# A change to a kernel

A Trainium2 kernel in raw Bass. Each change is traced through the code before it is run; then its result is given, and at the end why.

## The inputs

From the reference program:

~~~python
D_MODEL = 1024
BATCH = 1
SEQ = 512
DEPTH = 2
GRID_W = 64
CTX_LEN = 256
EPS = 1e-6
N_BRANCH = 4
BR_W = 512
CONV_K = 31
RET_HEADS = 4
RET_DIM = BR_W // RET_HEADS
MLSTM_HEADS = 4
MLSTM_DIM = BR_W // MLSTM_HEADS
MLSTM_CONV_K = 3
MLSTM_GATES = 4 * MLSTM_HEADS
ATTN_HEADS = 8
ATTN_KV_HEADS = 2
ATTN_DIM = BR_W // ATTN_HEADS
WINDOW = 128
BLOCK = 128
CHUNK = 128
ROPE_BASE = 10000.0
NEG_INIT = -1e30
PEER_HEADS = 8
PEER_KEYS = 128
PEER_EXPERTS = PEER_KEYS * PEER_KEYS
PEER_QDIM = 256
PEER_TOPK = 16
PEER_TOKENS = 128
CONV_IN = 2 * BR_W
RET_IN = 4 * BR_W
MLSTM_IN = 4 * BR_W + MLSTM_GATES
ATTN_IN = ATTN_HEADS * ATTN_DIM + 2 * ATTN_KV_HEADS * ATTN_DIM
GATE_IN = N_BRANCH * D_MODEL
IN_SPLITS = (CONV_IN, RET_IN, MLSTM_IN, ATTN_IN, GATE_IN)
P_IN = CONV_IN + RET_IN + MLSTM_IN + ATTN_IN + GATE_IN
kernel_name = "hybrid_gated_dit_peer_block"
~~~

The reference program's inputs, by name, type and shape:

~~~text
x: float32 [1, 512, 1024]
c: float32 [1, 1024]
ctx: float32 [1, 256, 1024]
c_ctx: float32 [1024]
mod_w: float32 [2, 1024, 6144]
mod_b: float32 [2, 6144]
norm1_g: float32 [2, 1024]
norm2_g: float32 [2, 1024]
w_in: float32 [2, 1024, 10000]
conv_w: float32 [2, 31, 512]
conv_b: float32 [2, 512]
conv_ln_g: float32 [2, 512]
conv_ln_b: float32 [2, 512]
ret_decay: float32 [2, 2, 4]
mlstm_conv_w: float32 [2, 3, 1024]
mlstm_conv_b: float32 [2, 1024]
mlstm_gate_b: float32 [2, 4, 4]
attn_sink: float32 [2, 8]
w_branch: float32 [2, 4, 512, 1024]
w_out: float32 [2, 1024, 1024]
peer_wq: float32 [2, 1024, 2048]
peer_keys: float32 [2, 2, 128, 128]
peer_u: float32 [2, 16384, 1024]
peer_v: float32 [2, 16384, 1024]
final_g: float32 [1024]
~~~

## The kernel

This version passes the check below. Parts that the changes do not touch are left out, as marked.

~~~python
from contextlib import ExitStack
from typing import NamedTuple
import numpy as np
import concourse.bass as bass
from concourse import mybir
P = 128
D = 1024
KD = D // P
CTX, LAT = 256, 512
TOK = CTX + LAT
NB = TOK // P
CB = CTX // P
DEPTH = 2
GRID_W = 64
BR = 512
BB = BR // P
# ... lines 17 to 23 left out
SLOTS = HEADS * TOPK
FINAL_AFTER = SLOTS + SLOTS // 4
NSCORE = 2 * HEADS * KEYS
# ... lines 27 to 32 left out
W = 256
WIDE = 2 * W
QK = KD // 2
# ... lines 36 to 60 left out
C1, L1 = Pass("c1", 1, 0, CTX, False), Pass("l1", 1, CTX, LAT, True)
PASSES = (C0, L0, C1, L1)
def blocks_of(p):
    return list(range(p.t0 // P, (p.t0 + p.n) // P))
# ... lines 65 to 69 left out
    nb = p.n // P
    return [d for d in range(2) if p.t0 or c != (0 if d == 0 else nb - 1)]
def next_dirs(p, c):
    nb = p.n // P
    return [d for d in range(2) if p.t0 == 0 or c != (nb - 1 if d == 0 else 0)]
def chunk_at(p, d, n):
    nb = p.n // P
# ... lines 77 to 88 left out
    buffer, before = {}, {}
# ... lines 90 to 109 left out
LEAD = 12
CONST = {}
def const_table():
    parts, at = [], 0
# ... lines 114 to 125 left out
        first = (d % (2 * nf)) < nf
# ... lines 127 to 157 left out
WOVEN = ("c0", "l1")
def woven(p):
# ... lines 160 to 168 stand in the diff
        s += [f"ret{h}"] * (h == 0 or not late(p)) + [f"rets{h}"]
    s += ["rows", "mlss0", "mls1", "mlss1", "attn"] + ["conv"] * late(p)
    return s + ([f"{x}{f}" for f in range(len(halves_of(p))) for x in ("merge", "out", "query")] if p.out else [])
STAGES = [("mod", "mod")] + [(s, p.name) for p in PASSES for s in pass_stages(p)] + [("final", "final")]
class Flow:
    def __init__(self, nc, ctx, known):
        self.nc, self.ctx, self.known = nc, ctx, known
        self.sems, self.count, self.marks = {}, {}, {}
# ... lines 177 to 181 left out
    def done(self, ins, sem, step=None, by=1):
        ins.then_inc(self.sem(sem), by)
        self.count[sem] += by
        if step is not None:
            self.marks[step] = (sem, self.count[sem])
        return ins
    def at(self, *step):
        sem, value = self.known[step] if self.known else ("first_building", 1)
        return self.sem(sem), value
    def mark(self, step, sem):
        self.sem(sem)
        self.marks[step] = (sem, self.count[sem])
def alternate(a, b, each=1):
    live = [a, b]
    while live:
        for g in list(live):
            for _ in range(each if g is b else 1):
                try:
                    cost = next(g)
# ... lines 201 to 206 left out
    for cost in a:
# ... lines 208 to 215 left out
def first(g, n):
    for _ in range(n):
        yield next(g)
# ... lines 219 to 225 stand in the diff
        for e in range(4):
            order.append(("quad", g, e))
# ... lines 228 to 232 left out
def late_units(p):
    part, taps = iter([(x, e) for x in merge_parts(p, 0)[0] for e in range(2)]), iter([("taps", h, x) for h in range(2) for x in range(8)])
# ... lines 235 to 238 left out
    order = [("conv", "conv_g", 0), ("conv", "conv_a", 0)] + merged(1) + some(2)
    order += [("conv", "conv_g", 1)] + some(2) + [("conv", "conv_a", 1)] + some(2)
    for _ in range(5):
# ... lines 242 to 245 left out
def merge_parts(p, f):
    every = [(j, i) for j in range(D // WIDE) for i in range(4)]
    if woven(p) and f == 0:
        return [x for x in every if x[1] < 3], [x for x in every if x[1] == 3]
# ... lines 250 to 255 stand in the diff
    return [(0, x) for x in range(4 if p.t0 == 0 else 0, 8)] + [(1, x) for x in range(8)]
def build(nc, ins, out, known):
    ctx = ExitStack()
    with ctx:
        fl = Flow(nc, ctx, known)
        at = fl.at
        SIZE = 53100
        arena = ctx.enter_context(nc.sbuf_tensor("arena", [P, SIZE], F32))
# ... lines 264 to 281 left out
        MA = take(SIZE - top[0])
# ... lines 283 to 312 left out
        def rows4(a, b):
            return a.rearrange("p (b t) -> p b t", b=b)
# ... lines 315 to 333 left out
        def HTk(p):
            return HT[:, 0:KD * p.n].rearrange("p (k t) -> p k t", k=KD)
# ... lines 336 to 342 left out
        def conv_work(p):
            if late(p):
                cp, sg = lay(4 * BB * LAT + KD * W + D, BB * (p.n + TAPS - 1), 2 * p.n)
                return rows4(cp, BB), rows4(sg, 2), rows4(cp[:, 0:BB * p.n], BB), sg[:, 0:p.n]
            if p.t0:
                cp, sg = lay(5 * D, BB * (p.n + TAPS - 1), 2 * p.n)
                sq, rs = lay(5 * D + BB * (p.n + TAPS - 1) + 2 * p.n, BB * p.n, p.n)
                return rows4(cp, BB), rows4(sg, 2), rows4(sq, BB), rs
            cp, sg, sq, rs = lay(MAN - (BB * (p.n + TAPS - 1) + 7 * p.n), BB * (p.n + TAPS - 1), 2 * p.n, BB * p.n, p.n)
            return rows4(cp, BB), rows4(sg, 2), rows4(sq, BB), rs
# ... lines 353 to 383 left out
        def mls_work(p, h=0):
            nb = p.n // P
            base = 3 * BB * LAT if p.out else 0
            if woven(p):
                early = 2 * p.n, 2 * p.n, nb * 2 * E1, nb * 2 * E1, nb * 2 * P, p.n, p.n, p.n, p.n, p.n, KD * P
# ... lines 389 to 410 left out
        def attn_work(p):
# ... lines 412 to 419 left out
            return dict(K=k, Kb=rows4(k, NB), V=rows4(v_, NB), raw=rows4(s_[:, 0:2 * p.n], 2),
                        S=s_.rearrange("p (s g n) -> p s g n", s=2, g=2), PT=pt.rearrange("p (g j i) -> p g j i", g=2, j=5),
                        diag=dg.rearrange("p (s g i) -> p s g i", s=2, g=2))
# ... lines 423 to 428 stand in the diff
            return ga, sc2, sh2, g2
        H2T = HT.rearrange("p (k f t) -> p k f t", k=KD, f=2)[:, :, 0, :]
        def query_pair(n):
            return ACC[:, 2 * n:2 * n + 2, :].rearrange("p k t -> p (k t)") if n < KD // 2 else \
                H2[:, (n - KD // 2) // 2, (n % 2) * WIDE:(n % 2 + 1) * WIDE]
# ... lines 434 to 441 left out
        def peer_work(call):
# ... lines 443 to 450 left out
            return dict(dots=dots, act=ac, w=w_, ws=WSP.rearrange("p (g x) -> p g x", g=4),
                        idxu=[iu.bitcast(U32)[:, x * SLOTS:(x + 1) * SLOTS] for x in range(2)],
                        idxt=[it.bitcast(U32)[:, x * SLOTS:(x + 1) * SLOTS] for x in range(IDX_RING)],
                        gate=[gt[:, x * SLOTS:(x + 1) * SLOTS] for x in range(2)],
# ... lines 455 to 457 left out
                        sif=rows4(sif, 16), cand=cand, cand2=cand2, cv=rows4(cv, HEADS), cif=ci.bitcast(U32),
                        ci=rows4(ci.bitcast(U32), HEADS), cu=i2.bitcast(U32), cf=cf, i1=i1, i2=i2,
                        ce=rows4(ce, HEADS), csum=cs)
# ... lines 461 to 466 stand in the diff
        def plan(name, parts):
# ... lines 468 to 479 left out
        def plan_gate(l, pn, f, j, i):
            plan_wide(("gate", pn, f, j, i), w_in[l], C_GATE + i * D + j * WIDE)
# ... lines 482 to 495 left out
        for p in PASSES:
            l, pn = p.l, p.name
            v = w_view(w_in[l], KD)
# ... lines 499 to 504 stand in the diff
                        plan((tag, pn, h), cols(conv_cols[tag] + h * W))
# ... lines 506 to 527 left out
            for f in range(len(halves_of(p))):
                parts = merge_parts(p, f)
                if late(p) and f == 0:
                    for what, *n in late_units(p):
                        if what == "conv":
                            plan((n[0], pn, n[1]), cols(conv_cols[n[0]] + n[1] * W))
                        if what == "merge":
                            (j, i), e = n
                            (plan_gate if e == 0 else plan_branch)(l, pn, f, j, i)
# ... lines 537 to 543 stand in the diff
                for g in range(HEADS // 2):
                    plan_wide(("wq", pn, f, g), ins["peer_wq"][l], g * WIDE)
        SLOT = {name: n for n, (name, _) in enumerate(PLAN)}
# ... lines 547 to 554 left out
        class Thread:
# ... lines 556 to 564 left out
            def stage(self, s):
                self.finish()
                self.part(s[1])
                n = STAGES.index(s)
                self.stg = s
                for other in ENG if n else ():
                    self.eng.wait_ge(*at("end", other, STAGES[n - 1]))
            def step(self, *step):
                fl.count[self.sem] += 1
                if step:
                    fl.marks[step] = (self.sem, fl.count[self.sem])
                return fl.sem(self.sem), 1
            def latest(self, but=0):
                return fl.sem(self.sem), fl.count[self.sem] - but
        def side_by_side(win, main, side, steps, share, costs=None):
            each = known[("cost", win)] if known else []
            total, past, given = sum(each) or 1.0, 0.0, 0
            for n, cost in enumerate(main):
                if costs is not None:
                    costs.append(cost)
                past += each[n] if each else 0.0
                while given < min(steps, int(steps * past / (total * share))) if each else False:
                    next(side)
                    given += 1
            for _ in range(steps - given):
                next(side)
# ... lines 591 to 593 left out
        def bank_of(name):
            return banks[banks_of[name]]
        @block.tensor
        def _(eng):
            mn, pr = Thread(eng, "tensor"), Thread(eng, "tensor")
            md = Thread(eng, "tensor")
            mm = nc.tensor.matmul
            def turn(dst, src, eye):
                return nc.tensor.transpose(dst, src, eye)
            def bank(name, ring=None):
                if ring is None:
                    x = taken["next"] % taken["banks"]
                    taken["next"] = x + 1
                else:
                    x = BESIDE[ring][taken[ring] % len(BESIDE[ring])]
                    taken[ring] += 1
                banks_of[name] = x
                if x in last_in:
                    eng.wait_ge(*at("read", last_in[x]))
                last_in[x] = name
                return banks[x]
# ... lines 615 to 620 left out
            def weight_wide(name):
                n = SLOT[name]
                eng.wait_ge(*at("loaded", name))
                return WRr[:, n % RING, :].rearrange("p (k n) -> p k n", k=QK)
            def used(name):
                fl.mark(("used", name), mn.sem)
# ... lines 627 to 667 left out
            def mod_group(th, l, g):
                b = bank(("mod", l, g), None if (l, g) in MOD_NOW else "mod")
                for half in range(KD // MOD_K):
# ... lines 671 to 678 left out
                    fl.mark(("used", name), th.sem)
                fl.mark(("full", ("mod", l, g)), th.sem)
# ... lines 681 to 684 left out
            def norm(p):
                mn.stage(("norm", p.name))
                if p is C0:
                    for _ in range(p.n // P + 1):
                        yield 0.1
                    return
                yield from norm_blocks(p, 0, token_parts(p)[0][1] // P)
            def norm_blocks(p, x0, x1):
                _, xn, _ = norm_work()
                for x in range(x0, x1):
                    t = blocks_of(p)[x]
                    for half in range(2):
                        b = bank(("xT", p.name, t, half))
                        eng.wait_ge(*at("xn", p.name, t))
                        for k in range(4):
                            kk = half * 4 + k
                            i = turn(b[:, k * P:(k + 1) * P], xn[:, x % 2, kk * P:(kk + 1) * P], ident)
                        i.then_inc(*mn.step("full", ("xT", p.name, t, half)))
                    yield 2.2
                yield 0.1
            def conv(p):
                mn.stage(("conv", p.name))
                yield from conv_part(p, 0)
            def conv_part(p, part):
                lo, hi = token_parts(p)[part]
                for h in range(2):
                    for tag in ("conv_g", "conv_a"):
                        for m in range(2):
                            w = weight((tag, p.name, h))
                            b = bank((tag, p.name, 2 * h + m, part))
                            for k in range(KD):
                                if k == KD // 2:
                                    yield (hi - lo) / 512 * 3.45
                                i = mm(b[:, 0:hi - lo], w[:, k, m * P:(m + 1) * P], HTk(p)[:, k, lo:hi], start=(k == 0), stop=(k == KD - 1))
                            i.then_inc(*mn.step("full", (tag, p.name, 2 * h + m, part)))
# ... lines 720 to 728 stand in the diff
                for half in range(2):
                    eng.wait_ge(*at("read", ("xT", p.name, blocks_of(p)[-1], half)))
                yield from conv_part(p, 1)
# ... lines 732 to 747 left out
            def conv_end(p):
                _, _, sq, _ = conv_work(p)
                for what, src in (("mean", YS(p, 0)), ("var", sq)):
# ... lines 751 to 754 left out
                    i.then_inc(*mn.step("full", ("conv", what, p.name)))
# ... lines 756 to 949 left out
            def attn_mix(p):
# ... lines 951 to 953 left out
                ring = ("attn" if p.t0 else "attn_c") if woven(p) else None
# ... lines 955 to 976 left out
                    fl.mark(("full", ("as", pn, t, f, 0)), mn.sem)
# ... lines 978 to 1023 left out
                        fl.mark(("probs_back", pn) + seq[x - 1], mn.sem)
                    yield 5.2 if p.t0 else 2.6
# ... lines 1026 to 1053 stand in the diff
                        b = bank(("branch", pn, f, j, i_, q), ring)
                        for m in range(2):
                            for k in range(BB):
                                i = mm(b[:, m * W:(m + 1) * W], w[:, k, (2 * q + m) * P:(2 * q + m + 1) * P], YS(p, i_)[:, k, half],
                                       start=(k == 0), stop=(k == BB - 1))
                        i.then_inc(*mn.step("full", ("branch", pn, f, j, i_, q)))
# ... lines 1060 to 1062 left out
            def outp(p, f):
                mn.stage((f"out{f}", p.name))
                pn = p.name
                def transposed(x, t):
                    for half in range(2):
# ... lines 1068 to 1072 left out
                        i.then_inc(*mn.step("full", ("hT", pn, t, half)))
# ... lines 1074 to 1134 left out
                nc.tensor.transpose(banks[5][:, at_col:at_col + P], src, ident).then_inc(*th.step("full", name))
# ... lines 1136 to 1164 left out
            def mixer(p):
                yield from norm(p)
                yield from normed(p)
# ... lines 1168 to 1205 left out
            costs = []
# ... lines 1207 to 1210 left out
            side, costs = peer(PC0), []
# ... lines 1212 to 1216 left out
            side, costs = peer(PL0), []
            side_by_side("t0", tail(L0, 1), side, ROUTE + SLOTS, 1.0, costs)
            fl.marks[("cost", "t0")] = costs
# ... lines 1220 to 1229 stand in the diff
            pr.part("peer2")
            share_banks(len(banks))
            for _ in rest(L1):
                pass
            share_banks(BANKS)
            side, costs = peer(PL1), []
# ... lines 1236 to 1242 left out
        def _(eng):
# ... lines 1244 to 1251 left out
                v.tensor_tensor(raw, b[:, 0:p.n], const(sin), ALU.mult).then_inc(*mn.step("read", (tag + "_rot", p.name, m)))
# ... lines 1253 to 1286 left out
            def norm(p):
                mn.stage(("norm", p.name))
                l, pn = p.l, p.name
                if p is C0:
                    for x in range(p.n // P):
                        scaled_shifted(p, x)
                        yield 0
                    yield 0
                    return
                if p.t0 == 0:
                    eng.wait_ge(*at("layer", l))
                    for s in range(2):
                        v.scalar_tensor_tensor(SC1[:, s * KD:(s + 1) * KD], SC1[:, s * KD:(s + 1) * KD], 1.0,
                                               par("n1g"), ALU.add, ALU.mult).then_inc(*mn.step())
                    fl.mark(("sc1", l), mn.sem)
                    decays(l)
                yield from norm_blocks(p, 0, token_parts(p)[0][1] // P)
# ... lines 1304 to 1309 left out
            def row_scaled(p, x):
# ... lines 1311 to 1316 left out
                if x >= 2:
                    eng.wait_ge(*at("full", ("xT", pn, t - 2, 1)))
                v.tensor_scalar(xn[:, x % 2, :], norm_rows(p, x), RSB[:, t:t + 1], None, ALU.mult).then_inc(*mn.step("xn", pn, t))
            def scaled_shifted(p, x):
                pn, t, s = p.name, blocks_of(p)[x], 0 if p.t0 else 1
                eng.wait_ge(*at("full", ("xT", pn, t, 1)))
                b = bank_of(("xT", pn, t, 1))
                for k in range(4):
                    kk = 4 + k
                    v.tensor_scalar(HTk(p)[:, kk, x * P:(x + 1) * P], b[:, k * P:(k + 1) * P],
                                    SC1[:, s * KD + kk:s * KD + kk + 1], SH1[:, s * KD + kk:s * KD + kk + 1],
                                    ALU.mult, ALU.add).then_inc(*mn.step("read", ("xT", pn, t, 1)))
            def norm_blocks(p, x0, x1):
                for x in range(x0, x1 + 1):
                    if x < x1:
                        row_scaled(p, x)
                    if x > x0:
                        scaled_shifted(p, x - 1)
                    yield 0
            def conv(p):
                mn.stage(("conv", p.name))
# ... lines 1338 to 1346 stand in the diff
                yield from convolved(p)
            def conv_part(p, part):
                pn, (lo, hi) = p.name, token_parts(p)[part]
                cp, sg, _, _ = conv_work(p)
                o = TAPS // 2
                for h in range(2):
                    for tag in ("conv_g", "conv_a"):
                        for m in range(2):
                            yield 0
                            if tag == "conv_a":
                                eng.wait_ge(*at("conv_sg", pn, h, m, part))
                                eng.wait_ge(*at("full", (tag, pn, 2 * h + m, part)))
                                b = bank_of((tag, pn, 2 * h + m, part))
                                v.tensor_tensor(cp[:, 2 * h + m, o + lo:o + hi], b[:, 0:hi - lo], sg[:, m, lo:hi], ALU.mult)\
                                    .then_inc(*mn.step("read", (tag, pn, 2 * h + m, part)))
                                fl.mark(("conv_glu", pn, h, part), mn.sem)
                            if h == 1 and tag == "conv_g" and hi == p.n and p is C0:
                                conv_taps(p, 0, m)
                            yield 0
# ... lines 1366 to 1419 left out
                    v.tensor_tensor(y[:, m, :], y[:, m, :], b[:, 0:p.n], ALU.subtract).then_inc(*mn.step("read", ("conv", "mean", pn)))
# ... lines 1421 to 1531 left out
                        fl.mark(("read", ("rB", pn, h, c)), mn.sem)
# ... lines 1533 to 1556 left out
                fl.mark(("used", ("mgate", pn, 0)), mn.sem)
# ... lines 1558 to 1562 left out
                v.tensor_scalar(F_[0:64, :], b[64:128, 0:p.n], GB[64:128, 1:2], None, ALU.add).then_inc(*mn.step("read", ("mgate", pn)))
# ... lines 1564 to 1711 left out
                            fl.mark(("read", ("mAB", pn, h, d, c, x)), mn.sem)
# ... lines 1713 to 1768 left out
            def attn_mix(p):
# ... lines 1770 to 1807 left out
                    v.tensor_reduce(MX[:, c], A["S"][:, x % 2, :, 0:n + 1], AX, ALU.max).then_inc(*mn.step())
# ... lines 1809 to 1819 left out
            def merge(p, f):
                mn.stage((f"merge{f}", p.name))
                yield from merge_part(p, f, merge_parts(p, f)[-1])
# ... lines 1823 to 1835 stand in the diff
                            v.scalar_tensor_tensor(g, g, 1.0, b[:, :], ALU.add, ALU.mult).then_inc(*mn.step("read", ("branch", pn, f, j, i_, q)))
                            eng.wait_ge(*mn.latest())
                            v.tensor_tensor(acc, acc, g, ALU.add).then_inc(*mn.step())
                        fl.mark(("gs_free", pn, f, j, i_, q), mn.sem)
# ... lines 1840 to 1954 left out
                fl.mark(("read", ("idxT", it)), r.sem)
            def gates(r, G, it):
# ... lines 1957 to 1961 left out
                v.tensor_tensor(G["gate"][it % 2].rearrange("p (h k) -> p h k", h=HEADS), G["ce"],
                                G["csum"].unsqueeze(2).to_broadcast([P, HEADS, TOPK]), ALU.mult).then_inc(*r.step())
# ... lines 1964 to 2076 left out
            def mixer(p):
                yield from norm(p)
                yield from normed(p)
# ... lines 2080 to 2120 left out
            for _ in side:
                pass
            pr.part("peer1")
            side = peer(PL0)
# ... lines 2125 to 2132 stand in the diff
            for _ in rest(L1):
                pass
# ... lines 2135 to 2155 left out
        def _(eng):
            mn, pr = Thread(eng, "scalar"), Thread(eng, "scalar")
            act = nc.scalar.activation
            def dma(dst, src, sem, step=None):
                fl.done(eng.dma_start(dst, src), sem, step, by=16)
# ... lines 2161 to 2180 left out
            def norm(p):
                mn.stage(("norm", p.name))
                if p is C0:
                    for x in range(p.n // P):
                        scaled_shifted(p, x)
                        yield 0
                    yield 0
                    return
                if p.t0 == 0:
                    decays(p.l)
                yield from norm_blocks(p, 0, token_parts(p)[0][1] // P)
            def decays(l):
                eng.wait_ge(*at("rabs", l))
                act(T8[1], T8[0], ACT.Exp, scale=-1.0).then_inc(*mn.step())
# ... lines 2195 to 2197 left out
                for d in range(2):
                    act(KDEC[:, 4 * d:4 * d + 4], LG[:, 4 * d:4 * d + 4], ACT.Exp,
                        scale=const("coldown" if d == 0 else "colup")).then_inc(*mn.step())
                    act(QDEC[:, 4 * d:4 * d + 4], LG[:, 4 * d:4 * d + 4], ACT.Exp,
                        scale=const("colup1" if d == 0 else "coldown1")).then_inc(*mn.step())
                act(CDEC, LG, ACT.Exp, scale=float(P)).then_inc(*mn.step())
# ... lines 2204 to 2209 left out
            def scaled_shifted(p, x):
                pn, t, s = p.name, blocks_of(p)[x], 0 if p.t0 else 1
                eng.wait_ge(*at("full", ("xT", pn, t, 0)))
                b = bank_of(("xT", pn, t, 0))
                eng.wait_ge(*at("sc1", p.l))
                for k in range(4):
                    act(HTk(p)[:, k, x * P:(x + 1) * P], b[:, k * P:(k + 1) * P], ACT.Identity,
                        bias=SH1[:, s * KD + k:s * KD + k + 1], scale=SC1[:, s * KD + k:s * KD + k + 1])\
                        .then_inc(*mn.step("read", ("xT", pn, t, 0)))
            def norm_blocks(p, x0, x1):
                for x in range(x0, x1 + 1):
                    if x < x1:
                        row_size(p, x)
                    if x > x0:
                        scaled_shifted(p, x - 1)
                    yield 0
# ... lines 2226 to 2234 stand in the diff
                yield from convolved(p)
            def conv_part(p, part):
                pn, (lo, hi) = p.name, token_parts(p)[part]
                _, sg, _, _ = conv_work(p)
                for h in range(2):
                    for tag in ("conv_g", "conv_a"):
                        for m in range(2):
                            yield 0
                            if tag == "conv_g":
                                if h:
                                    eng.wait_ge(*at("conv_glu", pn, 0, part))
                                eng.wait_ge(*at("full", (tag, pn, 2 * h + m, part)))
                                b = bank_of((tag, pn, 2 * h + m, part))
                                act(sg[:, m, lo:hi], b[:, 0:hi - lo], ACT.Sigmoid).then_inc(*mn.step("conv_sg", pn, h, m, part))
                                fl.mark(("read", (tag, pn, 2 * h + m, part)), mn.sem)
                            yield 0
# ... lines 2251 to 2266 left out
                                fl.mark(("read", (tag, pn, 2 * h + m)), mn.sem)
# ... lines 2268 to 2287 left out
                fl.mark(("read", ("conv", "var", pn)), mn.sem)
# ... lines 2289 to 2293 left out
            def ret(p, h):
# ... lines 2295 to 2297 left out
                for tag in ("rk", "rv", "rq"):
# ... lines 2299 to 2303 left out
                    elif tag == "rk" or p.out:
                        scale = float(P) ** -0.5 if tag == "rk" else 1.0
# ... lines 2306 to 2317 left out
                            fl.mark(("read", (tag, pn, c)), mn.sem)
# ... lines 2319 to 2328 left out
                        fl.mark(("read", ("rg", pn, 2 * h + m)), mn.sem)
# ... lines 2330 to 2352 left out
                        fl.mark(("read", ("rS", pn, h, c)), mn.sem)
# ... lines 2354 to 2370 left out
                        fl.mark(("read", ("rA", pn, h, c)), mn.sem)
# ... lines 2372 to 2380 left out
                        fl.mark(("read", ("ryT", pn, h, c)), mn.sem)
# ... lines 2382 to 2401 left out
            def mls(p, h):
# ... lines 2403 to 2413 left out
                    fl.mark(("read", (tag, pn, c)), mn.sem)
                def gated(tag, m):
# ... lines 2416 to 2438 left out
                        fl.mark(("read", ("mo", pn, 2 * h + m)), mn.sem)
# ... lines 2440 to 2510 left out
                fl.mark(("read", ("ak", pn, 0)), mn.sem)
# ... lines 2512 to 2537 left out
                        fl.mark(("read", ("aq", pn, c)), mn.sem)
# ... lines 2539 to 2544 left out
            def attn_mix(p):
# ... lines 2546 to 2571 left out
                for x in range(len(seq) + 2):
                    if x >= 2:
                        moved(x - 2, *seq[x - 2])
                    if 1 <= x <= len(seq):
# ... lines 2576 to 2578 left out
                        for g in range(AKV):
                            act(A["diag"][:, s, g, :], ident, ACT.Copy, scale=RC[:, 2 * s + g:2 * s + g + 1]).then_inc(*mn.step())
# ... lines 2581 to 2595 left out
                    if p.t0 == 0 and x == len(seq) + 1:
                        eng.wait_ge(*at("attn_kept", p.l))
                        eng.wait_ge(*mn.latest())
                        eng.sem_inc(*mn.step())
                    yield 0
# ... lines 2601 to 2610 stand in the diff
                        if past is not None:
                            eng.wait_ge(*at("gs_free", pn, f, *past, q))
                        eng.wait_ge(*at("full", ("gate", pn, f, j, i_, "pair", q)))
                        b = bank_of(("gate", pn, f, j, i_, "pair", q))
                        act(GS[:, q, :], b[:, :], ACT.Tanh, scale=0.5).then_inc(*mn.step("gsig", pn, f, j, i_, q))
                        fl.mark(("read", ("gate", pn, f, j, i_, "pair", q)), mn.sem)
# ... lines 2617 to 2620 left out
            def outp(p, f):
# ... lines 2622 to 2651 left out
                eng.sem_inc(*mn.step())
# ... lines 2653 to 2672 left out
                    fl.mark(("read", ("score", pn, t, g)), mn.sem)
# ... lines 2674 to 2695 left out
                    fl.mark(("read", ("wT", it)), pr.sem)
# ... lines 2697 to 2752 left out
            def mixer(p):
                yield from norm(p)
                yield from normed(p)
# ... lines 2756 to 2798 left out
            pr.part("peer1")
            side = peer(PL0)
# ... lines 2801 to 2808 stand in the diff
            for _ in rest(L1):
                pass
# ... lines 2811 to 2828 left out
        def _(eng):
            fl.done(nc.gpsimd.memset(EPSC, EPS), "eps_set", ("eps",))
            fl.done(nc.gpsimd.memset(GB, 0.0), "gb_zero", ("gb_zero",))
            def dma(dst, src, sem, step=None):
                fl.done(eng.dma_start(dst, src), sem, step, by=16)
# ... lines 2834 to 2843 left out
            for n in range(len(LATER_PLAN)):
                if n >= LATER_RING:
                    eng.wait_ge(*at("used", LATER_PLAN[n - LATER_RING]))
# ... lines 2847 to 2854 left out
            def gathers(call):
# ... lines 2856 to 2869 left out
                for it in range(call.first, last + 2):
# ... lines 2871 to 2873 left out
                    for n in range(SLOTS):
                        if it == call.first + 1 and call is not PC0 and n == 4:
# ... lines 2876 to 2879 left out
                            eng.sem_inc(fl.sem("gathers_allowed"), 1)
                        if it <= last:
                            gather("u", it, n)
                        if it > call.first:
                            if n == 0:
                                eng.wait_ge(*at("idxt", it - 1))
                                eng.sem_inc(fl.sem("gathers_allowed"), 1)
# ... lines 2887 to 2890 left out
        def _(eng):
            def dma(dst, src, sem, step=None, slow=False):
                fl.done(eng.dma_start(dst, src, allow_slow_non_contiguous=slow), sem, step, by=16)
# ... lines 2894 to 2919 left out
            def rows_in(p):
# ... lines 2921 to 2923 left out
                    eng.wait_ge(*at("end", e, before(p)))
# ... lines 2925 to 2931 stand in the diff
                        eng.wait_ge(*at("xn", p.name, t - 2))
# ... lines 2933 to 2950 left out
            for n, (name, parts) in enumerate(PLAN):
                if n < MODS:
                    if n >= MOD_RING:
                        eng.wait_ge(*at("used", PLAN[n - MOD_RING][0]))
# ... lines 2955 to 2958 left out
                if n >= MODS + RING:
                    eng.wait_ge(*at("used", PLAN[n - RING][0]))
                elif n >= MODS + RING // 2:
                    eng.wait_ge(*at("used", PLAN[0][0]))
                for dst, src in parts:
                    dma(dst(WRr[:, n % RING, :]), src, f"weights_loaded{n % RING}")
# ... lines 2965 to 2970 stand in the diff
                eng.wait_ge(*at("end", e, ("query1", "l1")))
            scores_left("l1", 2)
# ... lines 2973 to 2987 left out
def program(nc, ins, out, known):
    scratch = {"x_rows": nc.dram_tensor("x_rows", (NB, P, D), F32).ap(),
               "h2_rows": nc.dram_tensor("h2_rows", (10, P, D), F32).ap(),
               "score_rows": nc.dram_tensor("score_rows", (10, P, NSCORE), F32).ap(),
# ... lines 2992 to 2997 stand in the diff
    def chan(a):
# ... lines 2999 to 3013 left out
def kernel(**inputs):
# ... lines 3015 to 3018 left out
    for _ in range(2):
        nc = bacc.Bacc("TRN2", target_bir_lowering=False, num_devices=1)
        ins = {k: nc.dram_tensor(f"in_{k}", a.shape, F32, kind="ExternalInput").ap() for k, a in arrays.items()}
# ... lines 3022 to 3025 left out
~~~

## The check

Each version is built for the chip and then run in the instruction-level simulator with its race detector on. The run must end, and the outputs must be finite and agree with the reference within bounds. A version can fail by a data race, a semaphore race, a deadlock, NaN or inf, wrong values, a read of memory that it has not written, or a refusal by the build. The simulator fills memory that was never written with NaN and refuses most reads of bytes that still belong to an earlier tile. The race detector takes semaphore waits and drains, with what follows from them, as order. Queue order serves between TensorE's matmuls and transposes, except in the row-tile case below; on another engine it does not order a compute instruction's write after an earlier compute instruction's read, whatever the distance. It also counts as data races, when nothing orders them, two engines on one PSUM bank and 32-partition quadrant, reads included; two matmuls from different row tiles of one tiling mode into one bank and quadrant; and two Pool instructions in which different Q7 cores both read or both write the same 16 partitions, the cores being counted from each operand's start partition. A wait on an engine's compute instruction covers its earlier compute instructions. Most reads of SBUF or PSUM bytes last written under another tensor's name are refused, padding included.

## Change 1, to the kernel above

~~~diff
--- before.py
+++ after.py
@@ -160,9 +160,12 @@
     return p.name in WOVEN
 def late(p):
     return p.name == "l0"
+def gates_early(p, f):
+    return p.name == "l1" and f == 0
 def pass_stages(p):
     if woven(p):
         s = ["norm", "conv", "ret0", "rets0", "rets1", "mlss0", "mlss1", "attn"]
+        s[1:1] = ["gates"] * gates_early(p, 0)
         return s + [f"{x}{f}" for f in range(len(halves_of(p))) for x in ("merge", "out", "query")]
     s = ["norm"]
     for h in range(2):
@@ -219,7 +222,7 @@
 def units(p):
     nb, rotated = p.n // P, 1 if p.t0 else 0
     return dict(ret=12 + nb + 4 * rotated, scan=2 * nb + 4, mls=13 + nb, rows=2 + ROWS_LATER + nb, attn_in=9 + nb + 5 * rotated,
-                attn_mix=4 * nb + 2, merge=36)
+                attn_mix=4 * nb + 2, merge=12 if gates_early(p, 0) else 36)
 def query_units(p, f):
     order = []
     for g in range(HEADS // 2):
@@ -250,6 +253,8 @@
     if late(p) and f == 0:
         return [x for x in every if x[1]], [x for x in every if x[1] == 0]
     return [every]
+def merge_order(p, f):
+    return [x for part in merge_parts(p, f) for x in part]
 def first_branch(p, f):
     return 1 if late(p) and f == 0 else 0
 def tap_parts(p):
@@ -423,6 +428,12 @@
         ACC, H2, XO = lay(4 * BB * LAT, KD * W, 2 * D, 2 * D)
         ACC, H2, XO = rows4(ACC, KD), rows4(H2, 2), rows4(XO, 2)
         GS = rows4(H2[:, 0, :], 2)
+        GS_RING = rows4(MA[:, 4 * BB * LAT + KD * W:4 * BB * LAT + KD * W + 2 * D], 4)
+        GATES_OUT = rows4(MA[:, 5 * D:7 * D], 4)
+        def gate_slot(p, f, j, i_, q):
+            if not gates_early(p, f):
+                return GS[:, q, :]
+            return GS_RING[:, merge_order(p, f).index((j, i_)) % 2 * 2 + q, :]
         ODD = MA[:, 0:4 * BB * LAT].rearrange("p (c f t) -> p c f t", c=16, f=2)
         def out_work():
             ga, sc2, sh2, g2 = (ODD[:, 4 * x:4 * x + 4, 0, :] for x in range(4))
@@ -461,6 +472,7 @@
         w_in = ins["w_in"]
         modr, xd, h2d, scd = ins["mod_rows"], ins["x_rows"], ins["h2_rows"], ins["score_rows"]
         retd, mlsd, attd, m0d = ins["ret_state"], ins["mls_state"], ins["attn_kv"], None
+        gated = ins["gate_rows"]
         def w_view(a, k):
             return a.rearrange("(k p) n -> p k n", p=P)
         PLAN = []
@@ -499,6 +511,9 @@
             def cols(c0):
                 return whole(v[:, :, c0:c0 + W])
             conv_cols = {"conv_g": C_CONV_G, "conv_a": C_CONV_A}
+            if gates_early(p, 0):
+                for j, i in merge_order(p, 0):
+                    plan_gate(l, pn, 0, j, i)
             if woven(p):
                 for h in range(2):
                     for tag in ("conv_g", "conv_a"):
@@ -537,7 +552,8 @@
                     parts = parts[1:]
                 for part in parts:
                     for j, i in part:
-                        plan_gate(l, pn, f, j, i)
+                        if not gates_early(p, f):
+                            plan_gate(l, pn, f, j, i)
                         plan_branch(l, pn, f, j, i)
                 for j in range(D // WIDE):
                     plan_wide(("out", pn, f, j), ins["w_out"][l], j * WIDE)
@@ -720,9 +736,16 @@
                             if m == 1:
                                 used((tag, p.name, h))
                             yield (hi - lo) / 512 * 3.45
+            def early(p):
+                mn.stage(("norm", p.name))
+                yield from norm_blocks(p, 0, 2)
+                mn.stage(("gates", p.name))
+                for j, i_ in merge_order(p, 0):
+                    yield from gate_products(p, 0, j, i_)
             def opening(p):
-                yield from norm(p)
-                yield from conv(p)
+                mn.stage(("conv", p.name))
+                yield from norm_blocks(p, 2, 3)
+                yield from conv_part(p, 0)
             def rest(p):
                 eng.wait_ge(*at("end", "vector", "peer1"))
                 yield from norm_blocks(p, p.n // P - 1, p.n // P)
@@ -1026,28 +1049,32 @@
             def merge(p, f):
                 mn.stage((f"merge{f}", p.name))
                 yield from merge_part(p, f, merge_parts(p, f)[-1])
+            def gate_products(p, f, j, i_, ring=None):
+                pn, half = p.name, slice(f * W, (f + 1) * W)
+                b = {}
+                for e in range(2):
+                    name = ("gate", pn, f, j, i_, e)
+                    w = weight_wide(name)
+                    for q in range(2):
+                        if e == 0:
+                            b[q] = bank(("gate", pn, f, j, i_, "pair", q), ring)
+                        for m in range(2):
+                            for k in range(QK):
+                                i = mm(b[q][:, m * W:(m + 1) * W], w[:, k, (2 * q + m) * P:(2 * q + m + 1) * P],
+                                       HTk(p)[:, e * QK + k, half], start=(e == m == k == 0), stop=(e == m == 1 and k == QK - 1))
+                        if e:
+                            i.then_inc(*mn.step("full", ("gate", pn, f, j, i_, "pair", q)))
+                        elif q:
+                            i.then_inc(*mn.step())
+                        if q:
+                            used(name)
+                        yield 3.6
             def merge_part(p, f, part):
                 pn, half = p.name, slice(f * W, (f + 1) * W)
                 ring = "merge" if woven(p) and f == 0 and part[0][1] == 0 else None
                 for j, i_ in part:
-                    b = {}
-                    for e in range(2):
-                        name = ("gate", pn, f, j, i_, e)
-                        w = weight_wide(name)
-                        for q in range(2):
-                            if e == 0:
-                                b[q] = bank(("gate", pn, f, j, i_, "pair", q), ring)
-                            for m in range(2):
-                                for k in range(QK):
-                                    i = mm(b[q][:, m * W:(m + 1) * W], w[:, k, (2 * q + m) * P:(2 * q + m + 1) * P],
-                                           HTk(p)[:, e * QK + k, half], start=(e == m == k == 0), stop=(e == m == 1 and k == QK - 1))
-                            if e:
-                                i.then_inc(*mn.step("full", ("gate", pn, f, j, i_, "pair", q)))
-                            elif q:
-                                i.then_inc(*mn.step())
-                            if q:
-                                used(name)
-                            yield 3.6
+                    if not gates_early(p, f):
+                        yield from gate_products(p, f, j, i_, ring)
                     name = ("branch", pn, f, j, i_)
                     w = weight_wide(name)
                     for q in range(2):
@@ -1220,10 +1247,17 @@
             for _ in first(side, LEAD):
                 pass
             costs = []
-            side_by_side("c1", mixer(C1), side, 3 * SLOTS - LEAD, 1.0, costs)
+            side_by_side("c1", mixer(C1), side, 2 * SLOTS - LEAD, 1.0, costs)
             fl.marks[("cost", "c1")] = costs
+            for _ in first(side, LEAD):
+                pass
             costs = []
-            side_by_side("o1", opening(L1), side, SLOTS, 1.0, costs)
+            side_by_side("g1", early(L1), side, SLOTS - LEAD, 1.0, costs)
+            fl.marks[("cost", "g1")] = costs
+            for _ in first(side, LEAD):
+                pass
+            costs = []
+            side_by_side("o1", opening(L1), side, SLOTS - LEAD, 1.0, costs)
             fl.marks[("cost", "o1")] = costs
             for _ in side:
                 pass
@@ -1338,9 +1372,19 @@
                 v.memset(conv_work(p)[0], 0.0).then_inc(*mn.step())
                 eng.wait_ge(*mn.latest())
                 yield from conv_part(p, 0)
+            def early(p):
+                mn.stage(("norm", p.name))
+                yield from norm_blocks(p, 0, 2)
+                mn.stage(("gates", p.name))
+                for _ in merge_order(p, 0):
+                    for _ in range(4):
+                        yield 0
             def opening(p):
-                yield from norm(p)
-                yield from conv(p)
+                mn.stage(("conv", p.name))
+                v.memset(conv_work(p)[0], 0.0).then_inc(*mn.step())
+                eng.wait_ge(*mn.latest())
+                yield from norm_blocks(p, 2, 3)
+                yield from conv_part(p, 0)
             def rest(p):
                 yield from norm_blocks(p, p.n // P - 1, p.n // P)
                 yield from conv_part(p, 1)
@@ -1823,13 +1867,13 @@
             def merge_part(p, f, part):
                 pn = p.name
                 for j, i_ in part:
-                    for _ in range(4):
+                    for _ in range(0 if gates_early(p, f) else 4):
                         yield 0
                     for q in range(2):
                         eng.wait_ge(*at("gsig", pn, f, j, i_, q))
                         eng.wait_ge(*at("full", ("branch", pn, f, j, i_, q)))
                         b = bank_of(("branch", pn, f, j, i_, q))
-                        acc, g = query_pair(2 * j + q), GS[:, q, :]
+                        acc, g = query_pair(2 * j + q), gate_slot(p, f, j, i_, q)
                         if i_ == first_branch(p, f):
                             v.scalar_tensor_tensor(acc, g, 1.0, b[:, :], ALU.add, ALU.mult).then_inc(*mn.step("read", ("branch", pn, f, j, i_, q)))
                         else:
@@ -2125,8 +2169,13 @@
             side_by_side("t0", tail(L0, 1), side, ROUTE + SLOTS, 1.0)
             for _ in first(side, LEAD):
                 pass
-            side_by_side("c1", mixer(C1), side, 3 * SLOTS - LEAD, 1.0)
-            side_by_side("o1", opening(L1), side, SLOTS, 1.0)
+            side_by_side("c1", mixer(C1), side, 2 * SLOTS - LEAD, 1.0)
+            for _ in first(side, LEAD):
+                pass
+            side_by_side("g1", early(L1), side, SLOTS - LEAD, 1.0)
+            for _ in first(side, LEAD):
+                pass
+            side_by_side("o1", opening(L1), side, SLOTS - LEAD, 1.0)
             for _ in side:
                 pass
             pr.part("peer2")
@@ -2226,9 +2275,33 @@
             def conv(p):
                 mn.stage(("conv", p.name))
                 yield from conv_part(p, 0)
+            def early(p):
+                mn.stage(("norm", p.name))
+                yield from norm_blocks(p, 0, 2)
+                mn.stage(("gates", p.name))
+                pn = p.name
+                for a, (j, i_) in enumerate(merge_order(p, 0)):
+                    yield 0
+                    yield 0
+                    for q in range(2):
+                        n = 2 * a + q
+                        if n >= 4:
+                            eng.wait_ge(*at("gates_kept", n - 4))
+                        eng.wait_ge(*at("full", ("gate", pn, 0, j, i_, "pair", q)))
+                        b = bank_of(("gate", pn, 0, j, i_, "pair", q))
+                        act(GATES_OUT[:, n % 4, :], b[:, :], ACT.Tanh, scale=0.5)\
+                            .then_inc(*mn.step("read", ("gate", pn, 0, j, i_, "pair", q)))
+                        eng.wait_ge(*mn.latest())
+                        dma(gated[a, q], GATES_OUT[:, n % 4, :], f"gates_kept{n % 4}", ("gates_kept", n))
+                        yield 0
+                for x in range(4):
+                    eng.wait_ge(*at("gates_kept", n - x))
+                eng.wait_ge(*mn.latest())
+                eng.sem_inc(*mn.step())
             def opening(p):
-                yield from norm(p)
-                yield from conv(p)
+                mn.stage(("conv", p.name))
+                yield from norm_blocks(p, 2, 3)
+                yield from conv_part(p, 0)
             def rest(p):
                 yield from norm_blocks(p, p.n // P - 1, p.n // P)
                 yield from conv_part(p, 1)
@@ -2601,10 +2674,26 @@
             def merge(p, f):
                 mn.stage((f"merge{f}", p.name))
                 yield from merge_part(p, f, merge_parts(p, f)[-1])
+            def gates_back(p, a, q):
+                order = merge_order(p, 0)
+                if a >= len(order):
+                    return
+                if a >= 2:
+                    eng.wait_ge(*at("gs_free", p.name, 0, *order[a - 2], q))
+                dma(gate_slot(p, 0, *order[a], q), gated[a, q], f"gates_back{a % 2 * 2 + q}", ("gsig", p.name, 0, *order[a], q))
             def merge_part(p, f, part):
                 pn = p.name
                 past = None
                 for j, i_ in part:
+                    if gates_early(p, f):
+                        a = merge_order(p, f).index((j, i_))
+                        for q in range(2):
+                            if a == 0 and q == 0:
+                                for x in range(2):
+                                    gates_back(p, 0, x)
+                            gates_back(p, a + 1, q)
+                            yield 0
+                        continue
                     yield 0
                     yield 0
                     for q in range(2):
@@ -2801,8 +2890,13 @@
             side_by_side("t0", tail(L0, 1), side, ROUTE + SLOTS, 1.0)
             for _ in first(side, LEAD):
                 pass
-            side_by_side("c1", mixer(C1), side, 3 * SLOTS - LEAD, 1.0)
-            side_by_side("o1", opening(L1), side, SLOTS, 1.0)
+            side_by_side("c1", mixer(C1), side, 2 * SLOTS - LEAD, 1.0)
+            for _ in first(side, LEAD):
+                pass
+            side_by_side("g1", early(L1), side, SLOTS - LEAD, 1.0)
+            for _ in first(side, LEAD):
+                pass
+            side_by_side("o1", opening(L1), side, SLOTS - LEAD, 1.0)
             for _ in side:
                 pass
             pr.part("peer2")
@@ -2925,7 +3019,10 @@
                 scores_left(before(p)[1], 1)
                 if p.t0 == 0:
                     layer_vectors(p.l)
-                for x, t in enumerate(blocks_of(p)):
+                x_rows_in(p, range(2 if gates_early(p, 0) else p.n // P))
+            def x_rows_in(p, xs):
+                for x in xs:
+                    t = blocks_of(p)[x]
                     if p.l:
                         eng.wait_ge(*at("x_stored", t))
                     if x >= 2:
@@ -2965,6 +3062,8 @@
                 fl.mark(("loaded", name), f"weights_loaded{n % RING}")
                 if name in starts:
                     rows_in(starts[name])
+                if name == ("conv_a", "l1", 1):
+                    x_rows_in(L1, (2, 3))
                 if name[0] == "out" and name[3:] == ((1, 1) if name[2] == 0 else (0, 0)):
                     out_rows([p for p in PASSES if p.name == name[1]][0], name[2])
             for e in ENG:
@@ -2992,6 +3091,7 @@
                "ret_state": nc.dram_tensor("ret_state", (DEPTH, 2, 2, P, W), F32).ap(),
                "mls_state": nc.dram_tensor("mls_state", (DEPTH, 2, 2, P, 2 * E1), F32).ap(),
                "attn_kv": nc.dram_tensor("attn_kv", (DEPTH, P, 2 * CTX), F32).ap(),
+               "gate_rows": nc.dram_tensor("gate_rows", (8, 2, P, WIDE), F32).ap(),
                "mod_rows": nc.dram_tensor("mod_rows", (DEPTH, 2, 6 * D), F32).ap()}
     return build(nc, {**ins, **scratch}, out, known)
 def _arrays(i):
~~~

### Trace

1. The diff, in order.
   - `gates_early` is true for l1, f = 0. `pass_stages` inserts a "gates" stage between norm and conv.
   - `units`: merge becomes 12 for l1. `merge_order` flattens the merge parts.
   - `GS_RING` is MA 10240..12288 as four slots of 512. `GATES_OUT` is MA 5120..7168, also four slots. `gate_slot` picks the slot.
   - `gated` is DRAM `gate_rows` (8, 2, P, 512). PLAN puts l1's gate weights before its conv weights.
   - TensorE: `early`, a new `opening`, and `gate_products` split out of `merge_part`. The c1/g1/o1 side shares change on three engines.
   - Vector: `early`, `opening`, and a merge that reads `gate_slot`.
   - Scalar: `early` with DMAs on gates_kept0..3, and `gates_back` on gates_back0..3.
   - Sync: rows 0 and 1 of l1 load in `rows_in`, rows 2 and 3 after ("conv_a", "l1", 1).

2. Stage list. `s[1:1] = ["gates"] * True` gives norm, gates, conv, ...; for c0 the product is `[]`. Each engine's `stage` waits for all engines' end of the previous stage. The vector queue adds no step in "gates", so its end mark repeats the norm count, which is harmless.

3. Yields in g1.
   - TensorE: `norm_blocks(p, 0, 2)` gives 2 + 1 = 3, then 8 pairs times 4 = 32.
   - Vector: 3 + 32. Scalar: 3 + 8 * (2 + 2). All are 35, so `each[n]` stays in range.
   - o1: `norm_blocks(p, 2, 3)` yields 2 on each engine, then the conv yields, which are unchanged.

4. Side steps after t0. Old: LEAD + (3S - LEAD) + S = 4S. New: LEAD + (2S - LEAD) + LEAD + (S - LEAD) + LEAD + (S - LEAD) = 4S. All three engines carry the same edit. Whether the stores of x blocks fall inside the first LEAD steps is in lines left out.

5. `gate_rows` writes. For n = 0..3 there is no wait; n = 4 waits `gates_kept` 0, on the same semaphore gates_kept0; n = 15 waits 11. So one DMA is in flight per semaphore. `eng.wait_ge(*mn.latest())` precedes each DMA, so the Tanh has landed. After the loop n = 15, and `for x in range(4)` waits 15..12. The Trainium skill's DMA page says that only the completion semaphore shows landed data; all sixteen are waited for here, so the later reads of `gated[a, q]` on this queue are ordered.

6. Does `GATES_OUT` collide with conv work? For l1, cp starts at 5*D = 5120 and has 4*(512+30) columns, so the two overlap. The memset of cp is in stage conv, after scalar's end of gates, which follows the waits of step 5. Closed by `mn.stage(("conv", p.name))`.

7. Read-back ring. Item a uses slots a%2*2+q. At a = 0: items 0 and 1 are fetched with no wait. At a = 1: item 2 waits `gs_free` of item 0. At a = 5: item 6 waits item 4. At a = 7: item 8 returns at once. `gs_free` follows a vector instruction that waited `gsig`, so the previous DMA on the same semaphore is complete. The vector never waits for a fetch that scalar places behind that vector item, so there is no cycle.

8. Does the ring's second half, 11264..12288, meet other data while merge runs beside attention? The old GS ended at 11264. The layout in `attn_work` is left out, so this cannot be decided.

9. Sync order. Gate weights 0..15 precede conv_g0, and conv_a1 is entry 19. If `starts` fired only at a conv name, the gates could starve; the definition of `starts` is left out. Rows 2 and 3 wait `xn` of blocks 0 and 1, produced in stage norm. That wait is fine.

10. `gate_products`: the start flag is only at e = m = k = 0, in each q's own bank. The second column half finds its bits clear and overwrites, which agrees with the Trainium skill's PSUM page. `bank` waits for the previous tenant's read. Closed.

11. Now `opening`. The old version ran `norm(p)`, with blocks 0..2, in stage norm. Then `conv(p)` called `mn.stage(("conv", ...))`, so TensorE waited for the vector and scalar ends of norm before reading HT. The new version on TensorE is:
   `mn.stage(("conv", p.name))`
   `yield from norm_blocks(p, 2, 3)`
   `yield from conv_part(p, 0)`.
   `rest` starts at block 3 and the old norm ran blocks up to `token_parts(p)[0][1] // P`, so part 0 is tokens 0..384.

12. Who writes HT columns 256:384? `scaled_shifted(p, 2)` does: scalar for k = 0..3 (`act(HTk(p)[:, k, ...])`) and vector for k = 4..7, both now inside stage conv. They start after `full` of xT block 2 and mark ("read", ("xT", "l1", 4, half)). What does TensorE wait for between its transposes of block 2 and its first conv matmul, which reads `HTk(p)[:, k, lo:hi]` with 0:384?
   - The stage wait lies before the block-2 transposes and covers the gates stage only.
   - `norm_blocks` waits for `xn`, which precedes the HT writes.
   - `conv_part` has `weight(...)`, whose body is left out but which concerns the loaded weight, and `bank(...)`.

13. Could the bank wait supply the order? The transposes take banks r and r+1, and conv_g m = 0 takes r+2. Its `last_in` is an older gate pair unless the rotation has only two banks. An older gate's read by scalar precedes scalar's `scaled_shifted(2)` and never covers the vector writes. The rotation comes back to bank r, with its xT read wait, only after further products have already read all eight k.

14. Could the peer side steps order it? They run on `pr`, and about six of 116 are due after 2.3 of roughly 44 cost units. For cover, one of them would need TensorE to wait on vector work and on scalar work placed after `scaled_shifted(2)`. No printed line gives such a wait. `rest` shows the needed form: it waits ("read", ("xT", ..., half)) for both halves before `conv_part(p, 1)`. `opening` has no counterpart.

15. The other engines in `opening`: the vector memset of cp precedes `norm_blocks` and is waited with `latest`, and scalar's writes of sg come after its own HT writes. Neither restores the order for TensorE. The early gates read only tokens 0..256, behind the norm stage's end, so they are clean.

16. Weighing. The first conv matmul of l1 reads HT columns 256:384 with no wait on the two engines writing them. This follows from printed lines on every run, whatever the timing. Steps 8 and 9 are only possible faults in unseen lines; a starved weight queue would be met earlier if it existed. The forecast is a data race on HT between TensorE's conv_g read and the scalar and vector writes of block 2.

Verdict before the run: it fails with a data race (chance of passing: 5 in 100).

### Result

The version failed with a data race.

~~~text
RaceCondition: Single-core race (core 0)
READ(arena) without proper synchronization with prior op WRITE(arena) which is Activation instruction #922, but this READ is only synchronized with Activation instructions through #921.
Prior Instruction I-28533 : ACT Activation wait:S[c1_vector]>=2 out=[dt.float32@arena_set+12740:[[53100, 128], [1, 128]]] in=[dt.float32@bank4_set:[[512, 128], [1, 128]], dt.float32@arena_set+3684:[[53100, 128], [1, 1]], dt.float32@arena_set+3668:[[53100, 128], [1, 1]], 0] func=ActivationFunctionType.Identity  update:S[l1_scalar]++1
Current Instruction I-9432 :  PE Matmult wait:S[l1_scalar]>=26 out=[dt.float32@bank1_set:[[512, 128], [1, 384]]] in=[dt.float32@arena_set+12484:[[53100, 128], [1, 384]], dt.float32@arena_set+8388:[[53100, 128], [1, 128]]] start_tensor_calc=True stop_tensor_calc=False tile_size=(128, 128) tile_position=(0, 0) 
~~~

## Trying a fix

Step 12 found it. ACT #922 writes `arena_set+12740`, column 256 of the 384-column row that the PE Matmult reads from `arena_set+12484`; its wait, `S[l1_scalar]>=26`, does not cover #922, and the READ is synchronized only through #921. TensorE's `opening` needs both block-2 read waits, which also cover Vector's k = 4..7.

~~~diff
--- before.py
+++ after.py
@@ -746,4 +746,6 @@
                 mn.stage(("conv", p.name))
                 yield from norm_blocks(p, 2, 3)
+                for half in range(2):
+                    eng.wait_ge(*at("read", ("xT", p.name, blocks_of(p)[2], half)))
                 yield from conv_part(p, 0)
             def rest(p):
~~~

Each mark names the last of its engine's four writes of block 2, so both waits cover all eight k before conv reads them. Scalar and Vector write after the transposes and need nothing from conv, so no cycle forms; yields and counts stay equal. The remaining risk is hidden: the read-back ring's second half, 11264..12288, may overlap attention work in left-out lines while the first merge part runs beside it. Passing is somewhat likelier than failing. Chance of passing: 66 in 100.

The patched version passed the check.

The passing run confirms that the two waits close the reported race and that no other fault of this check lay behind it; the patched version was not run on a chip. The patch cures the fault and keeps the early gates and the late rows. It gives up only the unsafe overlap of block 2's copies with the first conv products. The forecast's doubt about the ring's second half, which rested on left-out lines, did not come true in this check.

## Why change 1 failed

The rule is that a read on one engine needs a wait that covers each other engine's writes to the same bytes. It comes from the message and the code; the Trainium skill's architecture page also says that engines run in parallel and synchronize only through semaphores. Before the change, `conv(p)` opened a new stage after block 2, and its end waits covered both writers. A chip could multiply stale HT columns, so harm is possible there (not run).

The trace in hindsight. The forecast was right, and for the right cause: steps 11 to 14 decided it, with the missing counterpart of the waits in `rest`. The message names only the ScalarE write; the VectorE half that step 12 adds has the same gap by the code. Steps 4, 8 and 9 left doubts on left-out lines: x-block stores, the ring's second half beside attention, and `starts`. The patched version keeps all three unchanged, so none breaks this check. Steps 12 to 14 also leaned on the left-out body of `weight` and on peer steps, so step 16 claimed too much in saying that the race follows from printed lines; the message confirms that nothing there covered the ScalarE write.

To carry over. When producer work is moved across a stage boundary whose entry waits ordered it before a consumer on another engine, check that the consumer's waits, with what follows from them, still cover the writes of every other engine to the bytes that it reads; where they do not, add a wait.
